# A change to a kernel

A Trainium2 kernel in raw Bass. Each change is traced through the code before it is run; then its result is given, and at the end why.

## The inputs

From the reference program:

~~~python
D_MODEL = 1024
BATCH = 1
SEQ = 256
DEPTH = 1
N_ATTN_HEADS = 8
HEAD_DIM = 64
D_ATTN = N_ATTN_HEADS * HEAD_DIM
ROT_DIM = HEAD_DIM // 4
ROPE_THETA = 500000.0
MOBA_BLOCK = 256
MOBA_TOPK = 3
MOBA_Q_CHUNK = 32
N_SSM_HEADS = 16
SSM_HEAD_DIM = 64
D_SSM = N_SSM_HEADS * SSM_HEAD_DIM
SSM_GROUPS = 2
SSM_HEADS_PER_GROUP = N_SSM_HEADS // SSM_GROUPS
D_STATE = 128
CONV_K = 4
SSD_CHUNK = 256
D_CONV = D_SSM + 2 * SSM_GROUPS * D_STATE
DT_MIN = 0.001
DT_MAX = 0.1
D_MIX = D_ATTN + D_SSM
D_IN_PROJ = 3 * D_ATTN + D_SSM + D_CONV + N_SSM_HEADS
SPLIT_POINTS = (D_ATTN, 2 * D_ATTN, 3 * D_ATTN, 3 * D_ATTN + D_SSM, 3 * D_ATTN + D_SSM + D_CONV)
D_FF = 2816
FFN_RESIDUAL_WEIGHT = 0.5
EPS = 1e-6
kernel_name = "hymba_moba_ssd_macaron_layer"
_drawn_inputs = setup_inputs
def setup_inputs(seed: int = 0) -> dict:
    key = jax.random.key(seed)
    ks = jax.random.split(key, 20)
    f32 = jnp.float32
    def normal(k, shape, scale):
        return jax.random.normal(k, shape, f32) * scale
    def gain(k, shape):
        return 1.0 + 0.02 * jax.random.normal(k, shape, f32)
    dt_init = jnp.exp(jax.random.uniform(ks[9], (DEPTH, N_SSM_HEADS), f32,
                                         math.log(DT_MIN), math.log(DT_MAX)))
    return {
        "x": normal(ks[0], (BATCH, SEQ, D_MODEL), 1.0),
        "ffn1_norm": gain(ks[1], (DEPTH, D_MODEL)),
        "ffn1_w1": normal(ks[2], (DEPTH, D_MODEL, D_FF), D_MODEL ** -0.5),
        "ffn1_w3": normal(ks[3], (DEPTH, D_MODEL, D_FF), D_MODEL ** -0.5),
        "ffn1_w2": normal(ks[4], (DEPTH, D_FF, D_MODEL), D_FF ** -0.5),
        "mix_norm": gain(ks[5], (DEPTH, D_MODEL)),
        "w_in": normal(ks[6], (DEPTH, D_MODEL, D_IN_PROJ), D_MODEL ** -0.5),
        "conv_w": normal(ks[7], (DEPTH, CONV_K, D_CONV), CONV_K ** -0.5),
        "conv_b": normal(ks[8], (DEPTH, D_CONV), 0.01),
        "dt_bias": dt_init + jnp.log(-jnp.expm1(-dt_init)),
        "A_log": jnp.log(jax.random.uniform(ks[10], (DEPTH, N_SSM_HEADS), f32, 1.0, 16.0)),
        "D_skip": 1.0 + 0.1 * jax.random.normal(ks[11], (DEPTH, N_SSM_HEADS), f32),
        "attn_out_norm": gain(ks[12], (DEPTH, D_ATTN)),
        "ssd_out_norm": gain(ks[13], (DEPTH, D_SSM)),
        "w_out": normal(ks[14], (DEPTH, D_MIX, D_MODEL), D_MIX ** -0.5),
        "ffn2_norm": gain(ks[15], (DEPTH, D_MODEL)),
        "ffn2_w1": normal(ks[16], (DEPTH, D_MODEL, D_FF), D_MODEL ** -0.5),
        "ffn2_w3": normal(ks[17], (DEPTH, D_MODEL, D_FF), D_MODEL ** -0.5),
        "ffn2_w2": normal(ks[18], (DEPTH, D_FF, D_MODEL), D_FF ** -0.5),
        "final_norm": gain(ks[19], (D_MODEL,)),
    }
def setup_inputs(seed=0):
    import zlib
    import numpy as np
    out = dict(_drawn_inputs(seed))
    spreads = {}
    factors = {'ffn1_norm': 4.797,
     'conv_b': 7.336,
     'attn_out_norm': 6.924,
     'ssd_out_norm': 4.88,
     'ffn2_norm': 8.0,
     'final_norm': 2.846}
    for name, (base, spread) in spreads.items():
        noise = np.random.default_rng([zlib.crc32(name.encode()), seed]).standard_normal(out[name].shape)
        drawn = base * np.exp(spread * noise) if base else spread * noise
        out[name] = jnp.asarray(drawn.astype(out[name].dtype))
    for name, factor in factors.items():
        out[name] = (out[name] * factor).astype(out[name].dtype)
    return out
~~~

## The kernel

This version passes the check below. Parts that the changes do not touch are left out, as marked.

~~~python
from contextlib import ExitStack
import numpy as np
import concourse.bass as bass
from concourse import mybir
P = 128
SEQ, D, F = 256, 1024, 2816
TT = SEQ // P
KD = D // P
HEADS, HD, ROT = 8, 64, 16
D_ATTN = HEADS * HD
SH, SP_, GROUPS = 16, 64, 2
D_SSM = SH * SP_
N_STATE, TAPS = 128, 4
D_CONV = D_SSM + 2 * GROUPS * N_STATE
D_IN = 3 * D_ATTN + D_SSM + D_CONV + SH
D_MIX = D_ATTN + D_SSM
CT = D_CONV // P
EPS = 1e-6
THETA = 500000.0
MASKED = -(2.0 ** 99)
RAW_SLOTS, HALF_SLOTS = 3, 6
HALF = 1024
FT = F // P
FI = FT // 2
PAIRS = FI - 1
MIX_UNIT0 = 3 * FI
CONV_ORDER = (8, 9, 10, 11, 0, 1, 2, 3, 4, 5, 6, 7)
CHUNKS = ("z0", "q", "k", "z1", "v")
M_CHUNK = {"z0": 0, "q": 16, "k": 20, "z1": 24, "v": 28}
M_CONV, M_OUT = 4, 32
CHUNK_COL = {"q": 0, "k": D_ATTN, "v": 2 * D_ATTN, "z0": 3 * D_ATTN, "z1": 3 * D_ATTN + 512}
OUT_ROWS = (4, 5, 6, 7, 8, 9, 10, 11, 0, 1, 2, 3)
# ... lines 33 to 41 stand in the diff
S1, S2, S3, S4 = range(4)
P_BANK = {1: 4, 2: 0, 3: 1, 4: 2, 5: 5, 6: 6, 7: 7}
GU_BANK = 3
C_ID, C_TRI, C_MASK, C_COS, C_SIN, C_SEL, C_AHEAD, C_END = 0, 128, 384, 512, 544, 576, 592, 848
LEAST = -3.0e38
DT_ROWS = 3 * SH
# ... lines 48 to 64 left out
def build(nc, x_in, w1s, w3s, w2s, norms, w_in, conv_w, conv_b, dt_bias, A_log, D_skip,
# ... lines 66 to 68 left out
    with ExitStack() as ctx:
        def sb(name, shape, dtype=f32):
            return ctx.enter_context(nc.sbuf_tensor(name, shape, dtype))
        def sem(name):
            return ctx.enter_context(nc.semaphore(name))
        raw = sb("raw", [P, RAW_SLOTS, 2 * HALF])
        w_hi = sb("w_hi", [P, HALF_SLOTS, HALF], f32r)
        w_lo = sb("w_lo", [P, HALF_SLOTS, HALF], f32r)
# ... lines 77 to 79 left out
        normed = sb("normed", [P, TT, D_MIX])
# ... lines 81 to 91 left out
        sumsq = sb("sumsq", [P, 2, 10])
        mean_sq = sb("mean_sq", [P, 10])
# ... lines 94 to 99 stand in the diff
        gu_lo = sb("gu_lo", [P, 2, SEQ], f32r)
        bias_col = sb("bias_col", [DT_ROWS, 1])
        dtT = sb("dtT", [DT_ROWS, SEQ])
        conv_acc = sb("conv_acc", [P, 4, SEQ])
        silu_g = conv_acc[:, 0, :]
        x_tok = sb("x_tok", [P, TT, D_SSM])
        z_silu = sb("z_silu", [P, TT, D_SSM])
# ... lines 107 to 116 left out
        with ExitStack() as mixer:
            xbc, qT, kT = (mixer.enter_context(nc.sbuf_tensor(name, shape, f32)) for name, shape in (
# ... lines 119 to 124 left out
        w2_sum = x_tok[:, :, :].rearrange("p t d -> p (t d)").rearrange("p (b c) -> p b c", b=4)
# ... lines 126 to 133 left out
        bank = ctx.enter_context(nc.psum_tensor("bank", [P, 8, 512], f32))
        G_BANK, U_BANK = 4, 5
        PAIR_T_BANK = 6
# ... lines 137 to 156 left out
        norm_loaded = [sem(f"norm_loaded{n}") for n in range(4)]
# ... lines 158 to 162 left out
        wdt_hi_ready = sem("wdt_hi_ready")
        wdt_ready = sem("wdt_ready")
# ... lines 165 to 170 stand in the diff
        pool_step = sem("pool_step")
        weighed = sem("weighed")
        scaled_left = sem("scaled_left")
        scaled_right = sem("scaled_right")
        scaled = sem("scaled")
# ... lines 176 to 178 left out
        gate_done = sem("gate_done")
        up_done = sem("up_done")
# ... lines 181 to 197 left out
        last_ready = sem("last_ready")
        pair_copied = sem("pair_copied")
# ... lines 200 to 205 stand in the diff
        gu_split = sem("gu_split")
        pair_used = sem("pair_used")
# ... lines 208 to 211 left out
        acc_ready = sem("acc_ready")
# ... lines 213 to 308 left out
        def _(sp):
            def load_x(t, c):
                cols = slice(c * 512, (c + 1) * 512)
# ... lines 312 to 333 left out
            for n in range(2):
                if n == 0:
                    w2_load(0, 0, 0, False)
                else:
                    for kind in range(3):
                        u = MIX_UNITS - 3 + kind
                        sp.wait_ge(half_ready, MIX_HALF0 + 2 * u + 2)
# ... lines 341 to 346 left out
                if n == 0:
                    sp.dma_start(cst[:, P:], consts[:, P:]).then_inc(consts_loaded, 16)
# ... lines 349 to 354 left out
                w2_load(n, FI - 1, 0)
                if n == 0:
                    for u in range(2):
                        sp.wait_ge(half_ready, MIX_HALF0 - 1 + u)
                        mix_load(sp, u)
                if n == 0:
                    sp.wait_ge(last_ready, 2)
                    mix_load(sp, 2)
# ... lines 363 to 369 stand in the diff
            sp.wait_ge(out_stored, 16 * 2 * TT)
        @block.gpsimd
        def _(pool):
            steps = [0]
            def step(ins):
                steps[0] += 1
                ins.then_inc(pool_step, 1)
# ... lines 377 to 405 stand in the diff
                step(pool.tensor_scalar(m, sumsq[:, 0, col:col + 1], 1.0 / 512, EPS, ALU.mult, ALU.add))
                pool.tensor_tensor(rstd[:, col:col + 1], m, minus_half[:, :], ALU.pow).then_inc(rstd_ready, 1)
            def rotate(tok):
                v = tok[:, :, :].rearrange("p t (h d) -> p t h d", h=HEADS)
                for t in range(TT):
# ... lines 411 to 417 left out
                    pool.tensor_tensor(r, r, rot_t[:, t, :, :], ALU.add).then_inc(rotated, 1)
            def softplus():
# ... lines 420 to 427 left out
                step(pool.tensor_tensor(p, p, e, ALU.mult))
                step(pool.tensor_scalar(v, v, 0.0, None, ALU.max))
                step(pool.tensor_tensor(dt, p, v, ALU.add))
                pool.wait_ge(neg_a_ready, 1)
                step(pool.tensor_scalar(w, dt, -1.0, None, ALU.mult))
                pool.tensor_tensor(w, w, dts[:, 3, 0, :].unsqueeze(1).to_broadcast([P, TT, SH]),
                                   ALU.mult).then_inc(a_ready, 1)
            def fold(n):
# ... lines 436 to 441 stand in the diff
                        continue
                    xs = x[:, t, c * 512:(c + 1) * 512]
                    pool.tensor_tensor(xs, w2_sum[:, part, :], xs, ALU.add).then_inc(folded, 1)
            def params_loads():
# ... lines 446 to 450 left out
                pool.dma_start(bias_col[0:SH, :], dt_bias.rearrange("(h a) -> h a", a=1)).then_inc(params_loaded, 16)
# ... lines 452 to 468 stand in the diff
            softplus()
            pool.wait_ge(transposed, 8)
            for t in range(TT):
                for j in range(2):
                    pool.wait_ge(x_tok_ready, 2 * j + t + 1)
                    pool.tensor_tensor(
                        normed[:, t, D_ATTN + j * 512:D_ATTN + (j + 1) * 512].rearrange("p (h d) -> p h d", d=SP_),
                        x_tok[:, t, j * 512:(j + 1) * 512].rearrange("p (h d) -> p h d", d=SP_),
                        skip16[:, 8 * j:8 * j + 8].unsqueeze(2).to_broadcast([P, 8, SP_]), ALU.mult).then_inc(skip_ready, 1)
# ... lines 478 to 481 left out
            rotate(k_tok)
# ... lines 483 to 495 stand in the diff
                act.wait_ge(loaded, count)
                dst = w_hi[:, slot, :]
                act.activation(by_tile(dst) if columns else dst, src, ACT.Copy).then_inc(hi_ready, 1)
            def ffn_hi(n, i, odd, kind):
                _, slot, src = ffn_half(n, i, odd, kind)
                u0 = FFN_UNIT0[n] + kind
                split_hi(slot, src, raw_loaded[u0 % RAW_SLOTS], i * 16 + loads_count(u0), True)
            def rows_hi(odd, kind, low):
                rows_wait(act, odd, kind, low)
                act.activation(rows_part(w_hi[:, ffn_half(0, 0, odd, kind)[1], :], low), rows_src(odd, kind, low),
                               ACT.Copy).then_inc(hi_ready if low else top_hi_ready, 1)
            def first_scale(t, c):
                done, left = (scaled_right, False) if c else (scaled_left, True)
                act.wait_ge(first_weighed, 1 if left else 3)
                act.wait_ge(rstd_ready, t + 1)
                part = normed[:, t, c * 512:(c + 1) * 512]
                act.activation(part, part, ACT.Identity, scale=rstd[:, t:t + 1]).then_inc(done, 1)
# ... lines 513 to 520 stand in the diff
                u = MIX_UNIT0 + m // 2
                split_hi(slot, src, raw_loaded[u % RAW_SLOTS], loads_count(u), by_columns(m))
            def square_x(n, t, c):
                if n:
                    act.wait_ge(x_ready, 4 * (n - 1) + 2 * t + c + 1)
# ... lines 526 to 536 stand in the diff
                r, right = 2 * (n % 2) + t, normed[:, t, 512:1024]
                act.activation(right, right, ACT.Identity, scale=rstd[:, r:r + 1]).then_inc(scaled_right, 1)
            def hT_hi_part(count, bank_n, row, t):
                act.wait_ge(transposed, count)
                act.activation(hT_hi[:, row:row + 4, t * P:(t + 1) * P],
                               bank[:, bank_n, :].rearrange("p (k c) -> p k c", k=4), ACT.Copy).then_inc(hT_hi_ready, 1)
            def norm_hi(n, t):
                for j in range(2):
                    hT_hi_part(hT_count(n) + 2 * t + j + 1, T_BANKS[j], 4 * j, t)
# ... lines 546 to 552 left out
            def sum4_hi(n, i):
# ... lines 554 to 557 left out
                act.activation(w_hi[:, SPLIT_REST[n], 0:512], w2_sum[:, T4, :], ACT.Copy).then_inc(sum4_hi_ready, 1)
            def sums_hi_part(n, i):
# ... lines 560 to 563 left out
                act.activation(sums_hi[:, :, :], w2_sum[:, 0:3, :], ACT.Copy).then_inc(sums_hi_ready, 1)
# ... lines 565 to 610 left out
            def third_pair(n):
# ... lines 612 to 618 left out
                act.wait_ge(gate_done, looped(n, 2, 1) + 1)
# ... lines 620 to 623 left out
            def last_step(n):
                i = FI - 1
# ... lines 626 to 628 left out
                for j in range(2):
                    last_hi(n, j)
# ... lines 631 to 636 stand in the diff
                act.wait_ge(pair_done, 2 * n + t + 1)
                g = bank[:, t, :].rearrange("p (j c) -> p j c", j=2)[:, :, 0:P]
                dst = z_silu[:, t, 0:2 * P].rearrange("p (j c) -> p j c", j=2)
# ... lines 640 to 682 left out
            act.dma_start(norm_row, norms[0].rearrange("(a d) -> a d", a=1)).then_inc(norm_loaded[0], 16)
# ... lines 684 to 695 left out
            for c in range(2):
                act.wait_ge(x_loaded[2 + c], 16)
                square_x(0, 1, c)
# ... lines 699 to 716 stand in the diff
            act.activation(select_r[:, :], cst[:, C_SEL:C_SEL + SH], ACT.Copy).then_inc(consts_r, 1)
            norm_hi(1, 1)
            mix_hi(4)
            mix_hi(5)
# ... lines 721 to 723 left out
            def chunk_out(c, t, func, dst):
# ... lines 725 to 728 left out
                act.activation(dst[:, t, :], bank[:, chunk_bank(c) + t, :], func).then_inc(proj_out, 1)
            def first_tap(j):
# ... lines 731 to 736 left out
                act.activation(conv_acc[:, j % 4, :], bank[:, conv_bank(j), 0:SEQ], ACT.Identity,
                               bias=conv_p[:, TAPS, c:c + 1], scale=conv_p[:, TAPS - 1, c:c + 1]).then_inc(tap_ready, 1)
# ... lines 739 to 745 left out
            def decay_exp(h):
# ... lines 747 to 749 left out
                for s, (a, b) in enumerate(((0, 256), (256, 384))):
                    act.activation(decay[:, h % 2, a:b], bank[:, 4 + h % 2, a:b], ACT.Exp,
                                   bias=dts[:, 7, s, h:h + 1]).then_inc(decay_ready, 1)
            def square_mix(col, first_col, count):
                for t in range(TT):
                    act.wait_ge(gated, count + t + 1)
                    act.activation(conv_acc[:, 2 * t:2 * t + 2, :],
                                   normed[:, t, first_col:first_col + 512].rearrange("p (a b) -> p a b", a=2), ACT.Square,
                                   accum_out=sumsq[:, 0, col + t:col + t + 1]).then_inc(sq_ready, 1)
# ... lines 759 to 763 left out
            def softmax_exp(h):
                act.wait_ge(max_ready, h + 1)
                for t, (a, b) in enumerate(((0, 128), (128, 384))):
                    act.activation(probs[:, h % 2, a:b], probs[:, h % 2, a:b], ACT.Exp,
                                   bias=row_bias[:, h, t:t + 1], scale=HD ** -0.5,
                                   accum_out=row_sum[:, t, h:h + 1]).then_inc(probs_ready, 1)
# ... lines 770 to 854 left out
            square_x(2, 1, 0)
            square_x(2, 1, 1)
            scale_right(2, 1)
            norm_hi(2, 1)
            ffn_steps(1)
# ... lines 860 to 866 stand in the diff
        @block.vector
        def _(dve):
            steps = [0]
            def step(ins):
# ... lines 871 to 873 left out
            def split_lo(half, columns):
                h, slot, src = half
# ... lines 876 to 880 left out
            def ffn_lo(n, i, odd, kind):
                split_lo(ffn_half(n, i, odd, kind), True)
            def mix_lo(m):
                split_lo(mix_half(m), by_columns(m))
            def update_x(n, t, c):
                dve.wait_ge(acc_ready, 4 * (n - 1) + 2 * t + c + 1)
# ... lines 887 to 897 stand in the diff
            def first_weigh(t, c):
                dve.wait_ge(norm_spread, c + 1)
                cols = slice(c * 512, (c + 1) * 512)
                dve.tensor_tensor(normed[:, t, cols], x[:, t, cols], bank[:, 2 + c, :], ALU.mult).then_inc(first_weighed, 1)
            def rows_lo(odd, kind, low):
                slot, order = ffn_half(0, 0, odd, kind)[1], 2 * odd + kind + 1
                dve.wait_ge(hi_ready if low else top_hi_ready, order)
                return dve.tensor_tensor(rows_part(w_lo[:, slot, :], low), rows_src(odd, kind, low),
                                         rows_part(w_hi[:, slot, :].bitcast(f32), low), ALU.subtract)
# ... lines 907 to 913 stand in the diff
                dve.wait_ge(weighed, weighed_count(n, t) - 1)
                dve.wait_ge(rstd_ready, rstd_count(n) + t + 1)
                r, left = 2 * (n % 2) + t, normed[:, t, 0:512]
                dve.tensor_scalar(left, left, rstd[:, r:r + 1], None, ALU.mult).then_inc(scaled_left, 1)
            def norm_half(n, t, c):
                if t == 0:
                    dve.wait_ge(norm_loaded[n], 16)
                dve.wait_ge(rstd_ready, rstd_count(n) + t + 1)
                r, cols = 2 * (n % 2) + t, slice(c * 512, (c + 1) * 512)
# ... lines 923 to 930 left out
            def norm_lo(n, t):
                for j in range(2):
                    hT_lo_part(hT_count(n) + 2 * t + j + 1, T_BANKS[j], 4 * j, t)
# ... lines 934 to 984 left out
            def last_lo(n, j):
                slot = FFN_SLOT[n][j]
                dve.wait_ge(last_hi_ready, 2 * n + j + 1)
                dve.tensor_tensor(in_two(w_lo[:, slot, :]), w2_blocks(n, 0)[:, 2 * j:2 * j + 2, :],
                                  in_two(w_hi[:, slot, :].bitcast(f32)), ALU.subtract).then_inc(last_ready, 1)
            def fold_sums(n):
                dve.wait_ge(fold_copied, n + 1)
                dve.wait_ge(sums_ready, PAIRS * (n + 1))
                dve.wait_ge(last_products, 3 * n + 1)
                dve.scalar_tensor_tensor(w2_sum[:, T1, :], bank[:, P_BANK[6], :], 0.5, w2_sum[:, T4, :],
                                         ALU.mult, ALU.add).then_inc(fold_sum, 1)
                dve.wait_ge(fold_sum, 4 * n + 1)
                dve.wait_ge(last_products, 3 * n + 3)
                dve.scalar_tensor_tensor(w2_sum[:, T3, :], bank[:, P_BANK[7], :], 0.5, w2_sum[:, T1, :],
                                         ALU.mult, ALU.add).then_inc(fold_sum, 1)
# ... lines 1000 to 1009 stand in the diff
                dve.wait_ge(silu_ready, looped(n, i, odd) + 1)
                dve.wait_ge(gu_split, FT * n + 2 * i + odd)
                dve.tensor_tensor(gu[:, odd, :], bank[:, GU_BANK, SEQ:], silu_g, ALU.mult).then_inc(gu_ready, 1)
            def product_lo(n, i, odd, cols=SEQ):
                dve.wait_ge(gu_hi_ready, looped(n, i, odd) + 1)
                dve.tensor_tensor(gu_lo[:, odd, 0:cols], gu[:, odd, 0:cols], gu_hi[:, odd, 0:cols].bitcast(f32),
# ... lines 1016 to 1031 left out
            def third_pair(n):
# ... lines 1033 to 1044 left out
                ffn_lo(n, 3, 1, 1)
                product_lo(n, 2, 1)
            def last_step(n):
                i = FI - 1
                second_lo(n, i - 1, 1)
                up_silu(n, i, 0)
                product_lo(n, i, 0)
                for j in range(2):
# ... lines 1053 to 1058 stand in the diff
            def pair_mul(n, t):
                dve.wait_ge(pair_silu_ready, 2 * n + t + 1)
                gu_tok, s = (v[:, t, 0:2 * P].rearrange("p (j c) -> p j c", j=2) for v in (normed, z_silu))
                u = bank[:, t, :].rearrange("p (j c) -> p j c", j=2)[:, :, P:2 * P]
                dve.tensor_tensor(gu_tok, u, s, ALU.mult).then_inc(pair_gu_ready, 1)
# ... lines 1064 to 1117 left out
            dve.wait_ge(rstd_ready, 1)
            right = slice(512, 1024)
            dve.scalar_tensor_tensor(normed[:, 0, right], x[:, 0, right], rstd[:, 0:1], bank[:, 3, :],
                                     ALU.mult, ALU.mult).then_inc(scaled_right, 1)
# ... lines 1122 to 1133 left out
            dve.wait_ge(rstd_ready, 2)
            left = normed[:, 1, 0:512]
            dve.wait_ge(first_weighed, 2)
# ... lines 1137 to 1157 stand in the diff
                              ALU.subtract).then_inc(wdt_ready, 1)
            mix_lo(4)
            mix_lo(5)
            v, ncs = (dts[:, j, :, :] for j in (0, 7))
            def softplus_argument():
                dve.wait_ge(dt_done, 1)
                step(dve.tensor_copy(v, bank[:, 6, 0:TT * SH].rearrange("p (t h) -> p t h", t=TT)))
                dve.scalar_tensor_tensor(dts[:, 1, :, :], v, -1.0, v, ALU.mult, ALU.min).then_inc(dt_arg, 1)
            def atanh_argument():
# ... lines 1167 to 1170 left out
                dve.tensor_tensor(e, e, p, ALU.mult).then_inc(atanh_arg, 1)
# ... lines 1172 to 1252 left out
            for m in range(5, MIX_HALVES):
# ... lines 1254 to 1297 left out
                if m == 40:
                    for kind in range(2):
                        ffn_lo(1, 0, 0, kind)
            update_x(2, 0, 0)
            update_x(2, 0, 1)
            weigh_x(2, 0, 0)
            weigh_x(2, 0, 1)
            scale_left(2, 0)
# ... lines 1306 to 1313 stand in the diff
            norm_lo(2, 1)
            ffn_steps(1)
            fold_right(1, 0)
            update_x(3, 0, 0)
# ... lines 1318 to 1326 stand in the diff
            def three(dst, lhs, rhs, start, stop):
                pe.matmul(dst, lhs[0], rhs[0], start=start, stop=False, skip_group_check=True)
                pe.matmul(dst, lhs[0], rhs[1], start=False, stop=False, skip_group_check=True)
                return pe.matmul(dst, lhs[1], rhs[0], start=False, stop=stop, skip_group_check=True)
            def hT(k, part):
                return hT_hi[:, k, part], hT_lo[:, k, part]
            def w_cols(slot, k):
                return tuple(w[:, slot, k * P:(k + 1) * P] for w in (w_hi, w_lo))
            def tok(t):
                return slice(t * P, (t + 1) * P)
            def columns_product(slot, dst, part=slice(0, SEQ), tiles=range(KD)):
                for k in tiles:
                    last = three(dst[:, part], w_cols(slot, k), hT(k, part), k == 0, k == KD - 1)
# ... lines 1340 to 1358 left out
            def down_second(n, i):
# ... lines 1360 to 1363 left out
                for j in (6, 5, 7):
                    last = product(n, j, start, stop)
                    if stop:
                        last.then_inc(last_products, 1)
                product(n, 3, start, False).then_inc(second_products, 1)
            def down_last(n):
                pe.wait_ge(last_ready, 2 * n + 2)
# ... lines 1371 to 1382 stand in the diff
                if kind == 0 and not (isinstance(f, int) and f == 0):
                    pe.wait_ge(gu_ready, f)
                columns_product(slot, bank[:, GU_BANK, kind * SEQ:(kind + 1) * SEQ]).then_inc(up_done if kind else gate_done, 1)
# ... lines 1386 to 1395 left out
            def pair_product(n, t, odd):
                s, other = FFN_SLOT[n][2 * odd:2 * odd + 2]
                dst = bank[:, t, odd * 2 * P:(odd + 1) * 2 * P].rearrange("p (w c) -> p w c", w=2)
                for k in range(KD):
# ... lines 1400 to 1405 left out
                    last = three(dst, hT(k, tok(t)), tuple(w[:, s:other + 1:other - s, k * P:(k + 1) * P] for w in (w_hi, w_lo)),
                                 k == 0, k == KD - 1)
                return last
            def pair_transposes(n, t):
                pe.wait_ge(pair_gu_ready, 2 * n + t + 1)
                for j in range(2):
                    a = j * SEQ + t * P
                    last = pe.transpose(bank[:, PAIR_T_BANK, a:a + P], normed[:, t, j * P:(j + 1) * P], ident)
                last.then_inc(pair_T, 1)
            def keep_clock(count, b=U_BANK):
                for _ in range(count):
                    pe.matmul(bank[:, b, 0:P], ident, ident, start=True, stop=True)
# ... lines 1418 to 1475 left out
            def dt_transposes():
                pe.wait_ge(dtT_ready, 1)
                pe.wait_ge(consts_loaded, 16)
                for t in range(TT):
                    last = pe.matmul(bank[:, 6, t * SH:(t + 1) * SH], dtT[:, tok(t)], cst[0:DT_ROWS, C_SEL:C_SEL + SH],
# ... lines 1481 to 1495 left out
            def cumsum_T():
                pe.wait_ge(cs_tok_ready, 2)
                for j, t in enumerate((0, 1, 1)):
                    last = pe.transpose(bank[:, 7, j * P:(j + 1) * P], cs_rows[:, t, :], ident)
                last.then_inc(csT_done, 1)
            def cb_products():
                pe.wait_ge(xbc_ready, 4)
                for g in range(GROUPS):
                    b, c = xbc[:, 8 + g, :], xbc[:, 10 + g, :]
                    pe.matmul(bank[:, 4 + g, 0:SEQ], b[:, 0:P], c, start=True, stop=True)
                    pe.matmul(bank[:, 4 + g, SEQ:SEQ + P], b[:, P:SEQ], c[:, P:SEQ], start=True, stop=True).then_inc(cb_done, 1)
            def x_transposes(j):
# ... lines 1508 to 1512 left out
                for t in range(TT):
                    for k in range(4):
                        last = pe.transpose(bank[:, 6 + t, k * P:(k + 1) * P], xbc[:, 4 * j + k, tok(t)], ident)
                    last.then_inc(xT_done, 1)
            def chunk_part(m, t):
                b, q, slot = chunk_bank(chunk_of(m)), m % 4, mix_half(m)[1]
                for k in range(2):
                    last = three(bank[:, b + t, :], hT(2 * q + k, tok(t)),
                                 tuple(w[:, slot, k * 512:(k + 1) * 512] for w in (w_hi, w_lo)),
                                 q == 0 and k == 0, q == 3 and k == 1)
                return last
            def first_chunk():
                pe.wait_ge(params_loaded, 16 * 6)
# ... lines 1526 to 1536 stand in the diff
                        last = chunk_part(m, t)
                        if t == 1:
                            last.then_inc(half_used, 1)
                        elif m == 3:
                            last.then_inc(z0_first, 1)
# ... lines 1542 to 1604 left out
            def probs_transposes(h):
# ... lines 1606 to 1608 left out
                for a in range(3):
                    last = pe.transpose(bank[:, probs_bank(h), a * P:(a + 1) * P],
# ... lines 1611 to 1621 left out
            def out_part(j, t, c):
                slot = mix_half(M_OUT + j)[1]
                return three(bank[:, 2 * t + c, :], hT(mix_row(OUT_ROWS[j]), tok(t)),
                             tuple(w[:, slot, c * 512:(c + 1) * 512] for w in (w_hi, w_lo)), j == 0, j == 11)
            def out_half(j):
# ... lines 1627 to 1632 left out
                for t in range(TT):
# ... lines 1634 to 1636 left out
                    for c in range(2):
                        last = out_part(j, t, c)
                last.then_inc(half_used, 1)
            def out_attention():
                pe.wait_ge(hT_ready, 14)
                for c in range(2):
                    for j in range(8, 12):
                        if c == 0:
                            pe.wait_ge(half_ready, MIX_HALF0 + M_OUT + j + 1)
                        last = out_part(j, 0, c)
                    last.then_inc(acc_ready, 1)
# ... lines 1648 to 1657 stand in the diff
                if m < M_CONV + CT:
                    conv_half(m - M_CONV)
                elif m < M_OUT:
# ... lines 1661 to 1715 left out
def looped(n, i, odd):
    return (FT - 2) * n + 2 * i + (odd - 2)
# ... lines 1718 to 1721 left out
def sq_count(n, t):
    return (0, 4, 14, 18)[n] + 2 * t
def rstd_count(n):
    return (0, 2, 10, 12)[n]
def hT_count(n):
    return (0, 4, 14)[n]
def chunk_bank(c):
    return {"z0": 0, "q": 2, "k": 0, "z1": 2, "v": 0}[c]
# ... lines 1730 to 1759 left out
~~~

## The check

Each version is built for the chip and then run in the instruction-level simulator with its race detector on. The run must end, and the outputs must be finite and agree with the reference within bounds. A version can fail by a data race, a semaphore race, a deadlock, NaN or inf, wrong values, a read of memory that it has not written, or a refusal by the build. The simulator fills memory that was never written with NaN and refuses most reads of bytes that still belong to an earlier tile. The race detector takes semaphore waits and drains, with what follows from them, as order. Queue order serves between TensorE's matmuls and transposes, except in the row-tile case below; on another engine it does not order a compute instruction's write after an earlier compute instruction's read, whatever the distance. It also counts as data races, when nothing orders them, two engines on one PSUM bank and 32-partition quadrant, reads included; two matmuls from different row tiles of one tiling mode into one bank and quadrant; and two Pool instructions in which different Q7 cores both read or both write the same 16 partitions, the cores being counted from each operand's start partition. A wait on an engine's compute instruction covers its earlier compute instructions. Most reads of SBUF or PSUM bytes last written under another tensor's name are refused, padding included.

## Change 1, to the kernel above

~~~diff
--- before.py
+++ after.py
@@ -33,9 +33,9 @@
 MIX_HALVES = 12 + 4 * len(CHUNKS) + 12
 MIX_UNITS = MIX_HALVES // 2
 MIX_HALF0 = 4 * FI
-MIX_SLOT = (4, 5, 2, 3, 0, 1)
-FFN_SLOT = ((0, 1, 3, 5), (2, 3, 0, 1))
-SPLIT_LEFT, SPLIT_REST = 4, (2, 5)
+MIX_SLOT = (4, 3, 2, 5, 0, 1)
+FFN_SLOT = ((0, 1, 3, 5), (2, 5, 0, 1))
+SPLIT_LEFT, SPLIT_REST = 4, (2, 3)
 FFN_UNIT0 = (0, MIX_UNIT0 + MIX_UNITS)
 FFN_HALF0 = (0, MIX_HALF0 + MIX_HALVES)
 T1, T3, T2, T4 = range(4)
@@ -94,6 +94,8 @@
         rstd = sb("rstd", [P, 10])
         row_mean = sb("row_mean", [P, 4])
         minus_half = sb("minus_half", [P, 1])
+        eps = sb("eps", [P, 1])
+        last_sq = sb("last_sq", [P, 1])
         norm_row = norm_w[0:1, 0, :]
         ones_row = mix_w[0:1, D:D + P]
         gu_hi = sb("gu_hi", [P, 2, SEQ], f32r)
@@ -165,6 +167,7 @@
         x_ready = sem("x_ready")
         sq_ready = sem("sq_ready")
         rstd_ready = sem("rstd_ready")
+        eps_ready = sem("eps_ready")
         left_mean_ready = sem("left_mean_ready")
         mean_ready = sem("mean_ready")
         out_weighed = sem("out_weighed")
@@ -200,6 +203,7 @@
         fold_copied = sem("fold_copied")
         fold_sum = sem("fold_sum")
         folded = sem("folded")
+        left_folded = sem("left_folded")
         silu_ready = sem("silu_ready")
         gu_ready = sem("gu_ready")
         gu_hi_ready = sem("gu_hi_ready")
@@ -363,7 +367,7 @@
                     for u in range(3, MIX_UNITS):
                         sp.wait_ge(half_ready, MIX_HALF0 + 2 * (u - 3) + 2)
                         mix_load(sp, u)
-            for t, c in ((0, 0), (0, 1), (1, 0)):
+            for t, c in ((0, 1), (0, 0), (1, 0)):
                 sp.wait_ge(scaled_right if c else scaled_left, 6 + t + 1)
                 cols = slice(c * 512, (c + 1) * 512)
                 sp.dma_start(out[t * P:(t + 1) * P, cols], normed[:, t, cols]).then_inc(out_stored, 16)
@@ -377,29 +381,18 @@
                 pool.wait_ge(pool_step, steps[0])
             pool.memset(cs_rows[:, :, :], 0.0).then_inc(zeros_ready, 1)
             pool.memset(ones_row, 1.0).then_inc(ones_ready, 1)
+            pool.memset(eps[:, :], EPS).then_inc(eps_ready, 1)
             step(pool.memset(minus_half[:, :], -0.5))
             step(pool.memset(bias_col[:, :], 0.0))
-            def left_mean(n, t):
-                r = 2 * (n % 2) + t
-                pool.wait_ge(sq_ready, sq_count(n, t) + 1)
-                pool.tensor_scalar(mean_sq[:, r:r + 1], sumsq[:, 0, r:r + 1], EPS, None, ALU.add).then_inc(left_mean_ready, 1)
             def mean_power(n, t):
                 r = 2 * (n % 2) + t
                 pool.wait_ge(mean_ready, 2 * n + t + 1)
                 pool.tensor_tensor(rstd[:, r:r + 1], row_mean[:, r:r + 1], minus_half[:, :], ALU.pow).then_inc(rstd_ready, 1)
-            def row_rstd(n, t):
-                left_mean(n, t)
-                mean_power(n, t)
             def weigh_first():
                 left = slice(0, 512)
                 pool.wait_ge(norm_loaded[3], 16)
                 pool.wait_ge(x_ready, 9)
                 pool.tensor_tensor(normed[:, 0, left], x[:, 0, left], norm_w[:, 1, left], ALU.mult).then_inc(out_weighed, 1)
-            def scale_weighed():
-                left = normed[:, 0, 0:512]
-                pool.wait_ge(out_weighed, 1)
-                pool.wait_ge(rstd_ready, rstd_count(3) + 1)
-                pool.tensor_scalar(left, left, rstd[:, 2:3], None, ALU.mult).then_inc(scaled_left, 1)
             def mix_rstd(col, order):
                 pool.wait_ge(sq_ready, order)
                 m = mean_sq[:, col:col + 1]
@@ -436,6 +429,8 @@
                 for j, (t, c, part) in enumerate(((0, 0, T4), (0, 1, T1), (1, 1, T3), (1, 0, T3))):
                     if j == 0:
                         pool.wait_ge(fold_copied, n + 1)
+                    if j == 0 and n == 0:
+                        pool.wait_ge(gu_ready, looped(0, FI - 1, 1) + 1)
                     if j in (1, 2):
                         pool.wait_ge(fold_sum, 4 * n + j)
                     if j == 3 and n == 0:
@@ -452,17 +447,19 @@
                 pool.dma_start(norm_w[:, 1, :], norms[1].partition_broadcast(P)).then_inc(norm_loaded[1], 16)
                 pool.dma_start(mix_w[:, 0:D_ATTN], attn_norm.partition_broadcast(P)).then_inc(mix_w_loaded, 16)
                 pool.dma_start(mix_w[:, D_ATTN:], ssd_norm.partition_broadcast(P)).then_inc(mix_w_loaded, 16)
-            row_rstd(0, 0)
+            pool.wait_ge(sq_ready, 1)
+            pool.tensor_scalar(mean_sq[:, 0:1], sumsq[:, 0, 0:1], EPS, None, ALU.add).then_inc(left_mean_ready, 1)
+            mean_power(0, 0)
             slot = ffn_half(0, 0, 0, 0)[1]
             pool.wait_ge(hi_ready, 1)
             pool.tensor_tensor(rows_part(w_lo[:, slot, :], 1), rows_src(0, 0, 1),
                                rows_part(w_hi[:, slot, :].bitcast(f32), 1), ALU.subtract).then_inc(low_ready, 1)
-            row_rstd(0, 1)
+            mean_power(0, 1)
             pool.wait_ge(first_products, 2)
             params_loads()
             fold(0)
             for t in range(TT):
-                row_rstd(1, t)
+                mean_power(1, t)
             pool.dma_start(norm_w[:, 0, :], norms[2].partition_broadcast(P)).then_inc(norm_loaded[2], 16)
             pool.wait_ge(scaled_right, 4)
             pool.dma_start(norm_w[:, 1, :], norms[3].partition_broadcast(P)).then_inc(norm_loaded[3], 16)
@@ -483,13 +480,11 @@
             for col in range(4, 10):
                 mix_rstd(col, col + 5)
             for t in range(TT):
-                row_rstd(2, t)
+                mean_power(2, t)
             fold(1)
-            left_mean(3, 0)
             weigh_first()
-            mean_power(3, 0)
-            scale_weighed()
-            row_rstd(3, 1)
+            for t in range(TT):
+                mean_power(3, t)
         @block.scalar
         def _(act):
             def split_hi(slot, src, loaded, count, columns):
@@ -513,8 +508,12 @@
             def mix_hi(m):
                 if m == 0:
                     act.wait_ge(first_products, PAIRS)
+                if m == 1:
+                    act.wait_ge(gate_done, looped(0, FI - 1, 1) + 1)
                 if m == 2:
                     act.wait_ge(second_products, PAIRS)
+                if m == 3:
+                    act.wait_ge(up_done, looped(0, FI - 1, 1) + 1)
                 if HALF_SLOTS <= m < MIX_HALVES:
                     act.wait_ge(half_used, m - HALF_SLOTS + 1)
                 _, slot, src = mix_half(m)
@@ -526,11 +525,36 @@
                 cols, r = slice(c * 512, (c + 1) * 512), 2 * (n % 2) + t
                 act.activation(z_silu[:, t, cols], x[:, t, cols], ACT.Square, scale=D ** -0.5,
                                accum_out=sumsq[:, c, r:r + 1]).then_inc(sq_ready, 1)
+                if c == 0 and n + t > 0:
+                    act.wait_ge(eps_ready, 1)
+                    act.wait_ge(sq_ready, sq_count(n, t) + 1)
+                    act.activation(mean_sq[:, r:r + 1], sumsq[:, 0, r:r + 1], ACT.Identity,
+                                   bias=eps[:, :]).then_inc(left_mean_ready, 1)
                 if c == 1:
                     act.wait_ge(sq_ready, sq_count(n, t) + 2)
                     act.wait_ge(left_mean_ready, 2 * n + t + 1)
                     act.activation(row_mean[:, r:r + 1], sumsq[:, 1, r:r + 1], ACT.Identity,
                                    bias=mean_sq[:, r:r + 1]).then_inc(mean_ready, 1)
+            def square_last():
+                for j in range(2):
+                    act.wait_ge(x_ready, 12 + j)
+                    cols = slice(512 + j * SEQ, 512 + (j + 1) * SEQ)
+                    act.activation(z_silu[:, 1, cols], x[:, 1, cols], ACT.Square, scale=D ** -0.5,
+                                   accum_out=last_sq[:, :] if j else sumsq[:, 1, 3:4]).then_inc(sq_ready, 1)
+                    act.wait_ge(sq_ready, sq_count(3, 1) + 2 + j)
+                    if j == 0:
+                        act.wait_ge(left_mean_ready, 8)
+                        act.activation(mean_sq[:, 3:4], sumsq[:, 1, 3:4], ACT.Identity,
+                                       bias=mean_sq[:, 3:4]).then_inc(left_mean_ready, 1)
+                    else:
+                        act.wait_ge(left_mean_ready, 9)
+                        act.activation(row_mean[:, 3:4], last_sq[:, :], ACT.Identity,
+                                       bias=mean_sq[:, 3:4]).then_inc(mean_ready, 1)
+            def scale_out():
+                act.wait_ge(out_weighed, 1)
+                act.wait_ge(rstd_ready, rstd_count(3) + 1)
+                left = normed[:, 0, 0:512]
+                act.activation(left, left, ACT.Identity, scale=rstd[:, 2:3]).then_inc(scaled_left, 1)
             def scale_right(n, t):
                 act.wait_ge(weighed, weighed_count(n, t))
                 act.wait_ge(rstd_ready, rstd_count(n) + t + 1)
@@ -631,6 +655,7 @@
                 fold_copy(n)
                 if n == 0:
                     mix_hi(0)
+                    mix_hi(1)
                 silu(n, i, 1)
                 product_hi(n, i, 1)
             def pair_silu(n, t):
@@ -699,18 +724,17 @@
             first_scale(1, 1)
             norm_hi(0, 1)
             ffn_steps(0)
-            mix_hi(1)
             act.wait_ge(params_loaded, 16 * 6)
             act.activation(wdt_parts[:, :, 0:SH], wdt[:, :, :], ACT.Copy).then_inc(wdt_hi_ready, 1)
             act.activation(wdt_parts[:, :, SH:2 * SH], wdt[:, :, :], ACT.Copy).then_inc(wdt_hi_ready, 1)
             mix_hi(2)
+            mix_hi(3)
             square_x(1, 0, 0)
             square_x(1, 0, 1)
             scale_right(1, 0)
+            norm_hi(1, 0)
             square_x(1, 1, 0)
-            norm_hi(1, 0)
             square_x(1, 1, 1)
-            mix_hi(3)
             act.wait_ge(consts_loaded, 16)
             act.activation(ident_r[:, :], ident, ACT.Copy).then_inc(consts_r, 1)
             act.activation(mask_r[:, :], cst[:, C_MASK:C_MASK + P], ACT.Copy).then_inc(consts_r, 1)
@@ -860,7 +884,8 @@
             for c in range(2):
                 square_x(3, 0, c)
             square_x(3, 1, 0)
-            square_x(3, 1, 1)
+            square_last()
+            scale_out()
             scale_right(3, 1)
             act.wait_ge(scaled_right, 8)
             act.dma_start(out[P:2 * P, 512:1024], normed[:, 1, 512:1024]).then_inc(out_stored, 16)
@@ -887,11 +912,20 @@
                 if n != 2:
                     if c:
                         dve.wait_ge(fold_sum, 4 * (n // 2) + 3 + t)
+                    elif (n, t) == (1, 1):
+                        dve.wait_ge(left_folded, 1)
                     else:
-                        dve.wait_ge(folded, 4 * (n // 2) + 3 * t + 1)
+                        dve.wait_ge(folded, 3 * (n // 2) + 3 * t + 1)
                 xs = x[:, t, c * 512:(c + 1) * 512]
                 dve.scalar_tensor_tensor(xs, bank[:, 2 * t + c, :], 1.0 if n == 2 else 0.5, xs,
                                          ALU.mult, ALU.add).then_inc(x_ready, 1)
+            def update_last():
+                dve.wait_ge(fold_sum, 8)
+                for j in range(2):
+                    dve.wait_ge(acc_ready, 12 + j)
+                    cols = slice(512 + j * SEQ, 512 + (j + 1) * SEQ)
+                    xs = x[:, 1, cols]
+                    dve.scalar_tensor_tensor(xs, bank[:, P_BANK[1] if j else 3, 0:SEQ], 0.5, xs, ALU.mult, ALU.add).then_inc(x_ready, 1)
             def scale_both(n, t):
                 norm_half(n, t, 0).then_inc(scaled_left, 1)
                 norm_half(n, t, 1).then_inc(scaled_right, 1)
@@ -907,7 +941,7 @@
             def weigh_x(n, t, c):
                 if t == 0:
                     dve.wait_ge(norm_loaded[n], 16)
-                dve.wait_ge(x_ready, 4 * (n - 1) + 2 * t + c + 1)
+                dve.wait_ge(x_ready, 4 * (n - 1) + 2 * t + c + 1 + (n + t + c == 5))
                 cols = slice(c * 512, (c + 1) * 512)
                 dve.tensor_tensor(normed[:, t, cols], x[:, t, cols], norm_w[:, n % 2, cols], ALU.mult).then_inc(weighed, 1)
             def scale_left(n, t):
@@ -1000,10 +1034,10 @@
             def fold_left():
                 xs = x[:, 1, 0:512]
                 dve.wait_ge(fold_sum, 2)
-                dve.tensor_tensor(xs, w2_sum[:, T3, :], xs, ALU.add).then_inc(folded, 1)
+                dve.tensor_tensor(xs, w2_sum[:, T3, :], xs, ALU.add).then_inc(left_folded, 1)
             def fold_right(n, t):
                 dve.wait_ge(last_products, 3 * n + 2)
-                dve.wait_ge(folded, 4 * n + t + 2)
+                dve.wait_ge(folded, 3 * n + t + 2)
                 xs = x[:, t, 512:1024]
                 dve.scalar_tensor_tensor(xs, bank[:, P_BANK[5], :], 0.5, xs, ALU.mult, ALU.add).then_inc(fold_sum, 1)
             def up_silu(n, i, odd):
@@ -1053,6 +1087,7 @@
                     last_lo(n, j)
                 if n == 0:
                     mix_lo(0)
+                    mix_lo(1)
                 up_silu(n, i, 1)
                 product_lo(n, i, 1)
                 fold_sums(n)
@@ -1137,21 +1172,20 @@
             dve.tensor_scalar(left, left, rstd[:, 1:2], None, ALU.mult).then_inc(scaled_left, 1)
             norm_lo(0, 1)
             ffn_steps(0)
-            mix_lo(1)
+            fold_left()
             update_x(1, 0, 0)
             fold_right(0, 0)
             update_x(1, 0, 1)
             weigh_x(1, 0, 0)
             weigh_x(1, 0, 1)
-            fold_left()
             scale_left(1, 0)
             update_x(1, 1, 0)
             fold_right(0, 1)
+            norm_lo(1, 0)
             update_x(1, 1, 1)
-            norm_lo(1, 0)
             mix_lo(2)
+            mix_lo(3)
             scale_both(1, 1)
-            mix_lo(3)
             norm_lo(1, 1)
             dve.wait_ge(wdt_hi_ready, 2)
             dve.tensor_tensor(wdt_parts[:, :, 2 * SH:], wdt[:, :, :], wdt_parts[:, :, 0:SH].bitcast(f32),
@@ -1306,8 +1340,8 @@
             norm_lo(2, 0)
             update_x(2, 1, 0)
             weigh_x(2, 1, 0)
+            ffn_lo(1, 0, 1, 0)
             update_x(2, 1, 1)
-            ffn_lo(1, 0, 1, 0)
             weigh_x(2, 1, 1)
             scale_left(2, 1)
             ffn_lo(1, 0, 1, 1)
@@ -1318,9 +1352,10 @@
             update_x(3, 0, 1)
             fold_right(1, 1)
             update_x(3, 1, 0)
-            update_x(3, 1, 1)
+            update_last()
+            dve.wait_ge(norm_loaded[3], 16)
+            weigh_x(3, 1, 1)
             norm_half(3, 0, 1).then_inc(scaled_right, 1)
-            weigh_x(3, 1, 1)
             norm_half(3, 1, 0).then_inc(scaled_left, 1)
         @block.tensor
         def _(pe):
@@ -1371,12 +1406,17 @@
                 pe.wait_ge(gu_split, FT * (n + 1))
                 for t in range(TT):
                     for c in range(2):
-                        for j in range(2):
-                            slot = FFN_SLOT[n][j]
-                            last = three(bank[:, 2 * t + c, :], (gu_hi[:, j, tok(t)], gu_lo[:, j, tok(t)]),
-                                         tuple(w[:, slot, c * 512:(c + 1) * 512] for w in (w_hi, w_lo)),
-                                         t + c + 1 - j == 3, j == 1)
-                        last.then_inc(acc_ready, 1)
+                        width = 256 if n + t + c == 3 else 512
+                        for a in range(0, 512, width):
+                            if a:
+                                pe.wait_ge(fold_copied, 2)
+                            for j in range(2):
+                                slot = FFN_SLOT[n][j]
+                                b = P_BANK[1] if a else 2 * t + c
+                                last = three(bank[:, b, 0:width], (gu_hi[:, j, tok(t)], gu_lo[:, j, tok(t)]),
+                                             tuple(w[:, slot, c * 512 + a:c * 512 + a + width] for w in (w_hi, w_lo)),
+                                             t + c + 1 - j == 3, j == 1)
+                            last.then_inc(acc_ready, 1)
             def gate_or_up(n, i, odd, kind):
                 f, (h, slot, _) = looped(n, i, odd), ffn_half(n, i, odd, kind)
                 pe.wait_ge(half_ready, h + 1)
@@ -1526,11 +1566,11 @@
                 pe.transpose(bank[:, G_BANK, 0:(TAPS + 1) * CT], conv_rows[:, :],
                              cst[0:(TAPS + 1) * CT, C_ID:C_ID + (TAPS + 1) * CT]).then_inc(conv_rows_T, 1)
                 norm_transposes(1, 0)
-                keep_clock(5, chunk_bank("z0"))
+                keep_clock(4, chunk_bank("z0"))
                 for t in range(TT):
                     for m in range(4):
                         pe.wait_ge(hT_ready, 4 + 2 * t + m // 2 + 1)
-                        if t == 0 and m == 2:
+                        if t == 0 and m == 3:
                             norm_transposes(1, 1)
                         if t == 0:
                             pe.wait_ge(half_ready, MIX_HALF0 + m + 1)
@@ -1648,10 +1688,11 @@
                 for j in (8, 9):
                     out_part(j, 1, 0)
                     out_part(j, 1, 1).then_inc(half_used, 1)
+                out_part(10, 1, 0)
                 norm_transposes(2, 0)
-                for c in range(2):
-                    out_part(10, 1, c)
-                    out_part(11, 1, c).then_inc(acc_ready, 1)
+                out_part(11, 1, 0).then_inc(acc_ready, 1)
+                out_part(10, 1, 1)
+                out_part(11, 1, 1).then_inc(acc_ready, 1)
             first_chunk()
             dt_product()
             for m in range(M_CONV, M_OUT + 8):
~~~

### Trace

1. Hunks in order.
- Slots: mix halves 1 and 3 swap to slots 3 and 5. `FFN_SLOT[1][1]` is 5 and `SPLIT_REST[1]` is 3.
- New `eps`, `last_sq`, `eps_ready`, `left_folded`.
- SP: store order (0,1), (0,0), (1,0).
- Pool: memset of `eps`. `left_mean`, `row_rstd` and `scale_weighed` are removed. `fold` gains a `gu_ready` wait. The first left mean is inline.
- ACT: `mix_hi` gains waits for m = 1 and 3. The left mean moves into `square_x`. `square_last` and `scale_out` are new. `mix_hi(1)` and `mix_hi(3)` move earlier.
- DVE: `folded` counts go from 4 to 3 per n, `fold_left` increments `left_folded`, `update_last` is new, `weigh_x` gains +1, calls are reordered.
- PE: the last block of `down_last` is split over banks 3 and 4. `keep_clock(4)`. `norm_transposes(1, 1)` moves to m = 3. `out_part(10, 1, 0)` moves ahead of `norm_transposes(2, 0)`.

2. `folded`. In the old count of 4 per n, n = 0 had three Pool increments plus `fold_left`, and n = 1 had four from Pool.
- New values: Pool gives 1 to 3 for n = 0 and 4 to 7 for n = 1.
- `update_x(1,0,0)` waits 1, `(3,0,0)` waits 4 (j = 0), `(3,1,0)` waits 7 (j = 3).
- `fold_right` waits 2, 3, 5, 6 (j = 1, 2). All counts match, and Pool is now the only producer.
- `fold_left` has its own wait on `fold_sum` 2. `update_x(1,1,0)` waits on `left_folded` 1 before touching the same `x` bytes.

3. `left_mean_ready`. Pool gives 1. ACT gives 2 at (0,1), 8 at (3,1,0) and 9 in `square_last`.
- Can ACT's 2 pass Pool's 1? `square_x(0,0,1)` waits on `left_mean_ready` 1 earlier on ACT, so it cannot.
- `mean_sq[:, r]` is rewritten on ACT two norms later. The earlier read is covered by `mean_ready`, Pool, `rstd_ready` and ACT's scale waits.
- `eps` is read only after `eps_ready` 1, as an fp32 [P,1] bias.
- `eps` and `last_sq` add a few bytes, and the SBUF total cannot be formed from the printed lines.

4. `square_last`. `sq_count(3,1)` = 20.
- `square_x(3,1,0)` gives 21, j = 0 gives 22, j = 1 gives 23. The waits 20+2+j match.
- `x_ready`: (3,1,0) gives 11 and `update_last` gives 12 and 13. `weigh_x(3,1,1)` waits 8+2+1+1+1 = 13. The term `n+t+c == 5` holds for no other call.
- `row_mean[3]` = left + eps, plus the first right half, plus `last_sq`. This is the full mean. `last_sq` is written under its name before the wait on 23.

5. `down_last`, n = 1, t = c = 1.
- a = 0 goes to bank 3 and a = 256 goes to bank 4, both at columns 0:256. `start` is `3 - j == 3`, true at j = 0 of each half, so each half opens a fresh group. `acc_ready` gives 12 and 13, as `update_last` waits.
- DVE reads bank 3 while PE writes bank 4, so these two do not collide.
- Earlier readers of bank 4 (product 1): `fold_sums` reads banks 6 and 7 and `fold_right` reads bank 5. `fold_copy` is left out. PE waits on `fold_copied` 2 before the write.
- `fold_copy(1)` precedes `product_hi` on ACT, and `down_last` needs `product_hi` through `gu_split`, so there is no cycle.

6. Slots for the first mix halves.
- `mix_hi(1)` writes slot 3, which is `FFN_SLOT[0][2]`, the odd gate weights. It waits on `gate_done` `looped(0,10,1)+1` = 20, the last gate product. `mix_lo(1)` follows through `split_lo`, whose waits are left out.
- Its raw load: m = 0 and m = 1 both belong to unit `MIX_UNIT0`, so no new load is needed.
- Cycle? Gate 20 waits on `gu_ready` 19 from `up_silu(0,10,0)`, which precedes `mix_lo(1)` on DVE.
- `mix_hi(3)` writes slot 5 after `up_done` 20.
- The order of the halves stays 0, 1, 2, 3 on both engines.

7. Slots for FFN 1. The last mix halves are m = 38..43 in slots 2, 5, 0, 1, 4, 3.
- `FFN_SLOT[1]` = (2, 5, 0, 1) follows m = 38..41, as the old (2, 3, 0, 1) did. `SPLIT_LEFT` 4 is m = 42 and `SPLIT_REST[1]` 3 is m = 43. The mapping is kept.
- Out parts j = 10 and 11 still end before the last `acc_ready` increments.

8. `fold(0)`, j = 0, writes `x[:, 0, 0:512]` and waits on `gu_ready` 20.
- `up_silu(0,10,1)` needs `silu`, which follows `fold_copy` and `mix_hi(1)`, and none of these waits on `folded`. No cycle arises.

9. Reorders in norm 1.
- ACT: `norm_hi(1,0)` now precedes `square_x(1,1,0)`. PE's `norm_transposes(1,0)` needs `scale_right(1,0)` and `scale_left(1,0)`, both issued earlier.
- DVE: `norm_lo(1,0)` precedes `update_x(1,1,1)`. `acc_ready` 4 comes from `down_last`, before `first_chunk`.
- Does the z0 chunk into banks 0 and 1 meet `update_x` reads? Bank 0 and bank 1 are read before the weighing that PE's transposes wait on.
- Do the transposes use banks 2 or 3, which `update_x(1,1,·)` reads? `T_BANKS` is left out, and PE's position for (1,0) is unchanged.
- `norm_transposes(1,1)` at m = 3 needs `scale_both(1,1)`, now after `mix_lo(3)`. `half_ready` for m = 2 and 3 comes from DVE calls that need only `mix_hi(2)` and `mix_hi(3)`, which are early on ACT.
- The `hT_ready` wait at m = 3 is 6, given by `norm_lo(1,0)`.

10. `out_attention`. Bank 2 gets j = 10 and then 11. Bank 3 gets 10 and then 11. `acc_ready` 7 and 8 keep their meaning, and within `out_attention` DVE's read of bank 2 overlaps only writes to bank 3.
- `ffn_lo(1,0,1,0)` moves ahead of `update_x(2,1,1)` and writes slot 0 (m = 40, j = 8). It is freed by the `half_used` increment that precedes both `acc_ready` increments.

11. Tail semaphores.
- `scaled_right` 7 comes from DVE `norm_half(3,0,1)` and 8 from ACT `scale_right(3,1)`. SP waits on 7 for `normed[:, 0, 512:]`. Can ACT's increment come first?
- Old order: `weigh_x(3,1,1)` followed `norm_half(3,0,1)` on DVE, so ACT's wait on `weighed` covered the DVE increment.
- New order: `weigh_x(3,1,1)` comes first. `scale_right(3,1)` waits on `weighed` and `rstd_ready` 14, and neither follows `norm_half(3,0,1)`.
- Just before it, `scale_out` waits on `out_weighed` and `rstd_ready` 13, both from Pool. `square_last` waits on `x_ready` 13 from `update_last`, which is earlier than `norm_half`.
- No printed line orders the DVE increment before the ACT increment. Value 7 can come from either engine.
- ACT's own `wait_ge(scaled_right, 8)` needs both increments and is sound.

12. `scaled_left`. Value 7 is meant from ACT `scale_out` and 8 from DVE `norm_half(3,1,0)`.
- In the old code Pool ran `scale_weighed` before `row_rstd(3,1)`, so `rstd_ready` 14 covered it.
- Now `norm_half(3,1,0)` waits on `rstd_ready` 14, which follows `mean_ready` 8 from `square_last`. `scale_out` is issued after `square_last` and is not covered.
- SP's wait on `scaled_left` 7 for (0,0) can be met by DVE's increment while `scale_out` still writes `normed[:, 0, 0:512]`. Lines 923 to 930 of `norm_half` are left out and lie outside the diff.

13. Weighing. Steps 2 to 10 close on printed lines. Steps 11 and 12 each find an SP wait at value 7 that increments from DVE and from ACT can both meet, with the old ordering removed.
- A data race on `normed` against the store arises only on a schedule where the other increment lands first.
- The unordered increments exist on every schedule.
- The forecast is a semaphore race, on `scaled_right` first and on `scaled_left` next.

Verdict before the run: it fails with a semaphore race (chance of passing: 10 in 100).

### Result

The version failed with a semaphore race.

~~~text
SemaphoreRace: Activation (I-1503) increments semaphore 144:scaled_right from 7 to 8 and is not ordered after SP (I-252)'s wait for it >= 7, which can be met by DVE (I-2723) (incremented it to 7) and also by this update: on hardware the wait may pass after either.
~~~

## Trying a fix

Step 11 found it: DVE I-2723, `norm_half(3, 0, 1)`, and Activation I-1503, `scale_right(3, 1)`, can each meet SP I-252's wait for `scaled_right` 7. Step 12 names the twin on `scaled_left`. Each second producer must wait for 7 itself.

~~~diff
--- before.py
+++ after.py
@@ -887,4 +887,5 @@
             square_last()
             scale_out()
+            act.wait_ge(scaled_right, 7)
             scale_right(3, 1)
             act.wait_ge(scaled_right, 8)
@@ -1357,4 +1358,5 @@
             weigh_x(3, 1, 1)
             norm_half(3, 0, 1).then_inc(scaled_right, 1)
+            dve.wait_ge(scaled_left, 7)
             norm_half(3, 1, 0).then_inc(scaled_left, 1)
         @block.tensor
~~~

Each added wait puts the increment to 8 after the increment to 7, so SP's waits have one possible producer. No cycle arises: `norm_half(3, 0, 1)` needs no ACT work after `square_last`, and `scale_out` precedes the new ACT wait. No buffer or count changes. The remaining risk is a second fault in the regrouped slots, banks or left-out waits that the first message hid; its lateness in the program makes that less likely. Chance of passing: 84 in 100.

The patched version passed the check.

The run confirms both added waits together; neither was tested alone, and the patched version was not run on a chip. The fault is cured. "Must wait for 7 itself" is too strong: a semaphore of its own for one increment of each pair would also serve. Given up is overlap on disjoint parts of `normed`: ACT's `scale_right(3, 1)` with DVE's `norm_half(3, 0, 1)`, and `norm_half(3, 1, 0)` with `scale_out`. Independence of `norm_half` rested on left-out lines.

## Why change 1 failed

An increment that a wait did not count is safe if ordered after the wait or after the increments it counted. Before the change, ACT's wait on `weighed` and DVE's on `rstd_ready` 14 gave that order.

A chip is exposed too (not run). The Trainium skill, "Trainium Architecture — The Big Picture", says engines synchronize only through semaphores. If ACT finishes first, SP can start to store `normed[:, 0, 512:1024]` before DVE has written it.

The trace in hindsight. Step 11 decided it, through the lost cover of `weighed`. Step 13 is wrong that steps 2 to 10 close on printed lines: several of them rest on left-out lines, listed below.

The second fault, on `scaled_left` in step 12, is not in the message. The patched version orders those two increments as well, so whether that fault fails alone is not run.

Steps that rested on left-out lines: 3 (ACT order of `square_x(0,0,1)`), 5 (`fold_copy`), 6 (`split_lo`), 7 (the slot rule of `mix_half`), 8 (`fold_copy` and `silu`), 9 (`T_BANKS`), 10 (waits before slot 0 is rewritten), 11 (`weighed_count`) and 12 (`norm_half`). The patched version leaves the code of steps 2 to 10 alone and passes, which settles the doubts of those steps for the simulator only. Its pass also shows no deadlock from `norm_half` with the added waits, but not whether the `scaled_left` fault would be reported without them.

To carry over. When two engines increment one semaphore and a third waits on a value short of the total, recheck after any reordering or change of engine what orders the increment that the wait does not count: it is safe if it comes after the increments that the wait counts, or after the wait itself. That order may rest only on where a neighbouring instruction sits in one engine's stream.
